# A change to a kernel

A Trainium2 kernel in raw Bass. Each change is traced through the code before it is run; then its result is given, and at the end why.

## The inputs

From the reference program:

~~~python
D_MODEL = 1024
BATCH = 1
SEQ = 256
DEPTH = 1
GDN_HEADS = 4
GDN_DK = 128
GDN_DV = 128
ML_HEADS = 4
ML_DK = 128
ML_DV = 128
CONV_WIDTH = 4
CHUNK = 64
GATE_SOFTCAP = 15.0
N_EXPERTS = 32
TOP_K = 4
D_EXPERT = 1024
SWIGLU_LIMIT = 7.0
SWIGLU_ALPHA = 1.702
EXPERT_BLOCK = 256
NORM_EPS = 1e-6
GDN_QK = GDN_HEADS * GDN_DK
GDN_V = GDN_HEADS * GDN_DV
ML_QK = ML_HEADS * ML_DK
ML_V = ML_HEADS * ML_DV
IN_WIDTHS = (GDN_QK, GDN_QK, GDN_V, GDN_V, GDN_HEADS, GDN_HEADS,
             ML_QK, ML_QK, ML_V, ML_V, ML_HEADS, ML_HEADS,
             D_MODEL, D_MODEL)
D_IN = sum(IN_WIDTHS)
SPLIT_POINTS = [int(s) for s in np.cumsum(IN_WIDTHS)[:-1]]
kernel_name = "hybrid_gdn_mlstm_moe_block"
~~~

The reference program's inputs, by name, type and shape:

~~~text
x: float32 [1, 256, 1024]
norm_mix: float32 [1, 1024]
w_in: float32 [1, 1024, 6160]
gdn_conv: float32 [1, 4, 1536]
gdn_a_log: float32 [1, 4]
gdn_dt_bias: float32 [1, 4]
gdn_norm: float32 [1, 128]
ml_conv: float32 [1, 4, 1024]
ml_b_i: float32 [1, 4]
ml_b_f: float32 [1, 4]
ml_norm: float32 [1, 512]
w_up_gdn: float32 [1, 512, 1024]
w_up_ml: float32 [1, 512, 1024]
w_out: float32 [1, 1024, 1024]
norm_ffn: float32 [1, 1024]
w_router: float32 [1, 1024, 32]
b_router: float32 [1, 32]
w_gate_up: float32 [1, 32, 1024, 2048]
b_gate_up: float32 [1, 32, 2048]
w_down: float32 [1, 32, 1024, 1024]
b_down: float32 [1, 32, 1024]
norm_final: float32 [1024]
~~~

## The kernel

This version passes the check below. Parts that the changes do not touch are left out, as marked.

~~~python
from contextlib import ExitStack
import concourse.bass as bass
from concourse import mybir
F32 = mybir.dt.float32
I32 = mybir.dt.int32
U32 = mybir.dt.uint32
ALU = mybir.AluOpType
ACT = mybir.ActivationFunctionType
AX = mybir.AxisListType
P = 128
GATE_SOFTCAP = 15.0
SWIGLU_LIMIT = 7.0
SWIGLU_ALPHA = 1.702
TOP_K = 4
NORM_EPS = 1e-6
# ... lines 16 to 21 stand in the diff
                  ml_b_i, ml_b_f, ml_norm, w_up_gdn, w_up_ml, w_out, norm_ffn, w_router,
                  b_router, w_gate_up, b_gate_up, w_down, b_down, norm_final, out):
    _, S, D = x.shape
    E = w_router.shape[2]
    FE = w_down.shape[2]
    H = gdn_a_log.shape[1]
    DH = gdn_norm.shape[1]
    T = S // P
    KC = D // P
# ... lines 31 to 37 stand in the diff
    c_ga = 4 * width
    c_gb = c_ga + H
    c_mq = c_gb + H
    c_mk, c_mv, c_mo = c_mq + width, c_mq + 2 * width, c_mq + 3 * width
    c_mi = c_mq + 4 * width
    c_gg = c_mi + 2 * H
    c_gm = c_gg + D
    PW = PIECE // KC
    in_cols = [c + PW * i for c, n in ((c_gq, 2), (c_gk, 2), (c_mq, 2), (c_mk, 2), (c_gv, 2), (c_mv, 2),
                                       (c_gz, 2), (c_mo, 2), (c_gg, 4), (c_gm, 4)) for i in range(n)]
    N_IN = len(in_cols)
    CONV_PIECES, NAT_FIRST, GATE_FIRST = 10, 10, 16
    UP_FIRST = N_IN
# ... lines 51 to 57 stand in the diff
        sems = {}
        def sem(name):
# ... lines 60 to 66 stand in the diff
        cvg = sb("cvg", [P, 3 * HC, S])
# ... lines 68 to 84 stand in the diff
        ub = lt[:, 2:4, :, :].rearrange("p h t i -> p (h t) i")
        st = ltm[:, 0:2, :, :].rearrange("p h t i -> p (h t) i")
        om = hn[:, 0, :].rearrange("p (t c) -> p t c", t=T)
        og = hn[:, 1, :].rearrange("p (t c) -> p t c", t=T)
        scr = cvm[:, 2 * HC - 2:2 * HC, :].rearrange("p a s -> p (a s)")
        ident = sb("ident", [P, P])
        triu = sb("triu", [P, P])
        striu = sb("striu", [P, P])
        ones = sb("ones", [P, P])
# ... lines 94 to 97 left out
        wsc = sb("wsc", [P, KC, 4 * H])
# ... lines 99 to 101 left out
        mnorm = sb("mnorm", [P, width])
        fnorm = sb("fnorm", [P, D])
        brt = sb("brt", [P, E])
        wr = sb("wr", [P, KC, E])
# ... lines 106 to 116 left out
        rows = sb("rows", [2 * H, S])
        arow = sb("arow", [H, S])
        cmrow = sb("cmrow", [H, S])
# ... lines 120 to 123 left out
        lg = sb("lg", [P, T, E])
# ... lines 125 to 127 left out
        g4 = sb("g4", [P, T, TOP_K])
        gsum = sb("gsum", [P, T])
        eiota = sb("eiota", [P, E])
        siota = sb("siota", [P, SLOTS])
# ... lines 132 to 144 stand in the diff
        B = [b[:, :] for b in bank] + [bank45[:, 0, :], bank45[:, 1, :], bank67[:, 0, :], bank67[:, 1, :]]
        onehot = decay[:, 0, :, :]
        weighted = decay[:, 1, :, :]
# ... lines 148 to 153 left out
        glu_u = cvm[:, 2:4, :].rearrange("p a s -> p (a s)")
        glu_s = cvm[:, 4:6, :].rearrange("p a s -> p (a s)")
        ysb = vb[:, :, :, :].rearrange("p h t i -> p (h t i)")
# ... lines 157 to 166 stand in the diff
        up_v = [w.rearrange("l (k p) c -> p (l k) c", p=P) for w in (w_up_ml, w_up_gdn)]
# ... lines 168 to 216 stand in the diff
        @block.gpsimd
        def _(pool):
            n = [0]
            def link(ins):
                n[0] += 1
                ins.then_inc(sem("pool_step"), 1)
                pool.wait_ge(sem("pool_step"), n[0])
            link(pool.memset(ident[:, :], 0.0))
            pool.affine_select(out=ident[:, :], in_=ident[:, :], compare_op=ALU.not_equal, fill=1.0, base=0,
                               pattern=[[-1, P]], channel_multiplier=1).then_inc(sem("ident_ready"), 1)
            link(pool.memset(ones[:, :], 1.0))
            pool.affine_select(out=triu[:, :], in_=ones[:, :], compare_op=ALU.is_ge, fill=0.0, base=0,
                               pattern=[[1, P]], channel_multiplier=-1).then_inc(sem("masks_ready"), 1)
            pool.affine_select(out=striu[:, :], in_=ones[:, :], compare_op=ALU.is_ge, fill=0.0, base=-1,
                               pattern=[[1, P]], channel_multiplier=-1).then_inc(sem("masks_ready"), 1)
            link(pool.memset(level[:, :, :], 0.0))
            for m, s in enumerate(LEVELS):
                v = level[:, m, :].rearrange("p (b h r) -> p b h r", h=2, r=s)[:, :, 1, :]
                link(pool.memset(v, -1.0))
                link(pool.affine_select(out=v, in_=v, compare_op=ALU.is_ge, fill=0.0, base=0,
                                        pattern=[[-2 * s, P // (2 * s)], [0, s]], channel_multiplier=1))
                pool.affine_select(out=v, in_=v, compare_op=ALU.is_ge, fill=0.0, base=s - 1,
                                   pattern=[[2 * s, P // (2 * s)], [0, s]],
                                   channel_multiplier=-1).then_inc(sem("levels_ready"), 1)
            pool.iota(eiota[:, :], [[1, E]], base=0, channel_multiplier=0,
                      allow_small_or_imprecise_dtypes=True).then_inc(sem("tables_ready"), 1)
# ... lines 243 to 254 stand in the diff
                dst = B[6 + j % 2]
                landed(pe, j)
                if 2 <= j <= CONV_PIECES + 1:
# ... lines 258 to 264 stand in the diff
                            lhs, rhs = hT[:, k, c * P:(c + 1) * P], w[:, k, :]
                        else:
                            lhs, rhs = w[:, k, c * P:(c + 1) * P], hT[:, k, :]
                        mm = pe.matmul(dst[:, c * S:(c + 1) * S], lhs, rhs, start=(k == 0), stop=(k == KC - 1))
                mm.then_inc(sem("piece_done"), 1)
            def transposes(src, banks, signal):
                for i, s in enumerate(src):
                    mm = pe.transpose(B[banks[i // 4]][:, (i % 4) * P:(i % 4 + 1) * P], s, ident[:, :])
                    if i % 4 == 3 or i == len(src) - 1:
# ... lines 274 to 289 left out
            pe.transpose(B[4][:, 0:96], prm[:, :], ident[0:96, 0:96]).then_inc(sem("prm_turned"), 1)
            for t in range(T):
                pe.wait_ge(sem("hn_ready"), t + 1)
                transposes([hn[:, t, k * P:(k + 1) * P] for k in range(KC)], [2 * t, 2 * t + 1], "h_turned")
            pe.wait_ge(sem("scal_loaded"), 32)
            pe.wait_ge(sem("hT_ready"), 2 * T)
            for t in range(T):
                for k in range(KC):
                    mm = pe.matmul(B[5][:, t * 4 * H:(t + 1) * 4 * H], hT[:, k, t * P:(t + 1) * P], wsc[:, k, :],
                                   start=(k == 0), stop=(k == KC - 1))
# ... lines 300 to 305 left out
            pe.matmul(B[5][:, 64 + 2 * H:64 + 4 * H], triu[:, :], g8[:, 1, :], start=True, stop=False,
                      skip_group_check=True)
            pe.matmul(B[5][:, 64 + 3 * H:64 + 4 * H], ones[:, :], g8[:, 0, H:2 * H], start=False, stop=True,
                      skip_group_check=True)
            pe.matmul(B[5][:, 96:96 + H], ones[:, :], g8[:, 0, 0:H], start=True, stop=True,
                      skip_group_check=True).then_inc(sem("cum_done"), 1)
            proj(2)
            pe.wait_ge(sem("row_source_ready"), 1)
            for t in range(T):
                pe.transpose(B[5][0:2 * H, 128 + t * P:128 + (t + 1) * P], rowsrc[:, t, :], ident[:, :])
            for t in range(T):
                mm = pe.transpose(B[4][0:H, 128 + t * P:128 + (t + 1) * P], acol[:, t, :], ident[:, :])
# ... lines 318 to 320 left out
            for i in range(HC):
                mm = pe.matmul(B[2 + i // 2][:, (i % 2) * S:(i % 2 + 1) * S], ones[:, :], attn[:, i, :, :],
# ... lines 323 to 325 left out
            for t in range(T):
                mm = pe.transpose(B[5][:, 480 + t * H:480 + (t + 1) * H], cmrow[:, t * P:(t + 1) * P], ident[0:H, 0:H])
            mm.then_inc(sem("runmax_turned"), 1)
            def spread(src, first, banks, signal):
                n = src.shape[0]
# ... lines 331 to 374 left out
            for h in range(H):
                pe.matmul(B[2 + h][:, 0:S], cvm[:, HC + h, 0:P], cvm[:, h, :], start=True, stop=True)
                pe.matmul(B[2 + h][:, S:S + P], cvm[:, HC + h, P:S], cvm[:, h, P:S], start=True,
# ... lines 378 to 383 left out
            pe.wait_ge(sem("conv_silu"), 3 * HC + 2 * HC)
            transposes([cvg[:, 2 * HC + h, t * P:(t + 1) * P] for h in range(H) for t in range(T)], (0, 1), "v_turned")
# ... lines 386 to 400 left out
            for t in range(T):
                for h in range(H):
                    for j in range(t + 1):
                        w = pt[:, h, t + j, :]
                        pe.matmul(B[2 + t][:, h * P:(h + 1) * P], w, mv_s[:, j, h * DH:(h + 1) * DH],
                                  start=(j == 0), stop=(j == t))
            for t in range(T):
                for h in range(H):
                    for j in range(t + 1):
                        mm = pe.matmul(B[4][:, t * H + h:t * H + h + 1], pt[:, h, t + j, :], ones[:, 0:1],
# ... lines 411 to 428 left out
            chunk_products(0, "u0_done", lambda h: (invT[:, h, 0, :], vb[:, h, 0, :]))
# ... lines 430 to 432 left out
            chunk_products(4, "o0_done", lambda h: (attn[:, h, 0, :], ua[:, h, :]))
            def lift(i):
                j = UP_FIRST + i
                landed(pe, j)
                if i == 0:
                    pe.wait_ge(sem("proj_taken"), N_IN - CONV_PIECES)
# ... lines 439 to 445 stand in the diff
                                       src[:, k, :], start=(k == 0), stop=(k == HC - 1))
                mm.then_inc(sem("piece_done"), 1)
            pe.wait_ge(sem("omT_ready"), 1)
# ... lines 449 to 454 left out
            chunk_products(0, "u1_done", lambda h: (invT[:, h, 1, :], ub[:, h, :]))
            pe.wait_ge(sem("u1_ready"), 1)
            pe.wait_ge(sem("omT_ready"), 1)
            chunk_products(2, "au_done", lambda h: (attn[:, h, 1, :], ua[:, h, :]))
            pe.wait_ge(sem("og_ready"), 1)
            transposes([og[:, t, h * P:(h + 1) * P] for h in range(H) for t in range(T)], (4, 5), "og_turned")
            pe.wait_ge(sem("ogT_ready"), 1)
            lift(2)
            lift(3)
            pe.wait_ge(sem("lift_taken"), 4)
# ... lines 465 to 471 stand in the diff
                            kk = 2 * i + k
                            mm = pe.matmul(B[2 * t + n], gate_g[:, kk, t * P:(t + 1) * P], w[:, k, n * HALF:(n + 1) * HALF],
                                           start=(kk == 0), stop=(kk == KC - 1))
                mm.then_inc(sem("piece_done"), 1)
            for t in range(T):
                pe.wait_ge(sem("h2_ready"), t + 1)
                transposes([hn[:, t, k * P:(k + 1) * P] for k in range(KC)], [4 + 2 * t, 5 + 2 * t], "h2_turned")
            pe.wait_ge(sem("h2T_ready"), 2 * T)
            pe.wait_ge(sem("tail_params"), 16 * 5)
            for k in range(KC):
                mm = pe.matmul(B[0][0:E, 0:S], wr[:, k, :], hT[:, k, :], start=(k == 0), stop=(k == KC - 1))
            mm.then_inc(sem("logitsT_done"), 1)
            pe.wait_ge(sem("logitsT_ready"), 1)
            for t in range(T):
                mm = pe.transpose(B[1][:, t * E:(t + 1) * E], eq_rows[:, t * P:(t + 1) * P], ident[0:E, 0:E])
            mm.then_inc(sem("logits_done"), 1)
# ... lines 488 to 497 stand in the diff
            mm.then_inc(sem("gates_turned"), 1)
            def gather(n):
                pe.wait_ge(sem("onehot_ready"), 2 * T * (n + 1) if isinstance(n, int) else n * (2 * T) + 2 * T)
                for b in range(2):
                    if isinstance(n, int):
# ... lines 503 to 505 left out
                    for k in range(KC // 2 * b, KC // 2 * (b + 1)):
# ... lines 507 to 510 left out
            def gate_up(n, e, local):
                pe.wait_ge(sem("xT_ready"), n * 2 + 2)
                pe.wait_ge(sem("picked_ready"), n * 2 + 2)
                if e == 0:
                    if not isinstance(n, int):
                        pe.wait_ge(sem("gu_taken"), n * 2)
                else:
                    pe.wait_ge(sem("gu_taken"), n * 2 + 1)
                for half in range(2):
                    for side in range(2):
                        at = side * FE + half * HALF
# ... lines 522 to 536 stand in the diff
                pe.wait_ge(sem("turned_copied"), n * 2)
                pe.wait_ge(sem("xT_ready"), n * 2)
                for i in range(0, 8, 2):
                    landed_in_pair(pe, n, local + i)
                    landed_in_pair(pe, n, local + i + 1)
                    for k in range(2):
                        block_ = i + k
                        col = (block_ % 4) * P + (block_ // 4) * SLOTS
# ... lines 545 to 551 stand in the diff
                                    mm.then_inc(sem("piece_done"), 1)
            def turn_act(n, e):
                pe.wait_ge(sem("act_ready"), n * 2 + (e + 1))
                for c in range(4):
                    mm = pe.transpose(B[6 + e][:, c * P:(c + 1) * P], act[:, e, c * P:(c + 1) * P], ident[:, :])
                mm.then_inc(sem("act_turned"), 1)
            def turn_weighted(n):
                pe.wait_ge(sem("weighted_ready"), n * (2 * T) + 2 * T)
                for t in range(T):
                    mm = pe.transpose(B[6][:, t * P:(t + 1) * P], weighted[:, t, :], ident[:, :])
                mm.then_inc(sem("weighted_turned"), 1)
            def scatter(n):
                pe.wait_ge(sem("y_copied"), n * 2)
                pe.wait_ge(sem("scat_ready"), n)
                for t in range(T):
                    for half in range(2):
                        mm = pe.matmul(B[2 * t + half], scat[:, t, :], ysb[:, half * HALF:(half + 1) * HALF],
# ... lines 569 to 585 stand in the diff
                pe.wait_ge(sem("onehot_ready"), n * (2 * T) + 4 * T)
                for b in (1, 0):
                    if b == 0:
                        pe.wait_ge(sem("turned_copied"), n * 2 + 1)
                    for k in range(KC // 2 * b, KC // 2 * (b + 1)):
# ... lines 591 to 593 left out
                    mm.then_inc(sem("gathered"), 1)
                pe.wait_ge(sem("xT_ready"), n * 2 + 3)
                turn_act(n, 1)
# ... lines 597 to 602 stand in the diff
                down(n, 8)
                gate_up(n, 1, 16)
# ... lines 605 to 608 left out
            pe.wait_ge(sem("scat_ready"), last)
            down(last, 0)
            pe.wait_ge(sem("y_copied"), last * 2)
            for t in range(T):
                for half in range(2):
                    mm = pe.matmul(B[2 * t + half], scat[:, t, :], ysb[:, half * HALF:(half + 1) * HALF],
                                   start=False, stop=True, skip_group_check=True)
            mm.then_inc(sem("sums_done"), 1)
        @block.vector
        def _(dve):
            steps = [0]
            def link(ins):
                steps[0] += 1
                ins.then_inc(sem("dve_step"), 1)
                dve.wait_ge(sem("dve_step"), steps[0])
            def signal(ins, name):
                ins.then_inc(sem(name), 1)
            def bc(ap, shape):
                return ap.to_broadcast(shape)
            dve.wait_ge(sem("x_squared"), T)
            link(dve.tensor_scalar(ss[:, 0:T], ss[:, 0:T], 1.0 / D, NORM_EPS, ALU.mult, ALU.add))
# ... lines 630 to 644 left out
            signal(dve.tensor_tensor(pre[:, :, :], B[5][:, 0:T * 4 * H].rearrange("p (t c) -> p t c", t=T),
                                     bc(sbias[:, :].unsqueeze(1), [P, T, 4 * H]), ALU.add), "pre_ready")
# ... lines 647 to 654 left out
            def conv(j):
                for c in range(2):
                    i = 2 * j + c
                    if i < 2 * HC:
                        dst, col, stride = cvg[:, i, :], i, 3 * HC
                    elif i < 4 * HC:
                        dst, col, stride = cvm[:, i - 2 * HC, :], 3 * HC * TAPS + i - 2 * HC, 2 * HC
                    else:
                        dst, col, stride = cvg[:, i - 2 * HC, :], i - 2 * HC, 3 * HC
                    src = B[6 + j % 2][:, c * S:(c + 1) * S]
# ... lines 665 to 723 left out
            for h in range(H):
                src = B[4 + h // 2][:, (h % 2) * S:(h % 2 + 1) * S]
# ... lines 726 to 832 left out
            dve.tensor_scalar(ss[:, :], ss[:, :], 1.0 / DH, NORM_EPS, ALU.mult, ALU.add).then_inc(sem("ml_ms_ready"), 1)
# ... lines 834 to 864 left out
            def merge_m(i):
                dve.wait_ge(sem("piece_done"), UP_FIRST + i + 1)
# ... lines 867 to 886 left out
            link(dve.tensor_tensor(og[:, 1, :], og[:, 1, :], B[2], ALU.add))
            for t in range(T):
                head_norm(og, scr, t, None, None, t * H)
            dve.tensor_scalar(ss[:, :], ss[:, :], 1.0 / DH, NORM_EPS, ALU.mult, ALU.add).then_inc(sem("gdn_ms_ready"), 1)
            dve.wait_ge(sem("gdn_root"), 1)
            link(dve.reciprocal(rstd[:, :], rstd[:, :]))
            for t in range(T):
                gated(og, t, bc(gnorm[:, :].unsqueeze(1), [P, H, DH]), z_s, "og_ready")
            for b in range(2):
                dve.wait_ge(sem("og_turned"), b + 1)
                ins = dve.tensor_copy(cvg[:, 2 * HC + 2 * b:2 * HC + 2 * b + 2, :].rearrange("p h i -> p (h i)"), B[4 + b])
# ... lines 898 to 901 left out
            for i in range(2):
                dve.wait_ge(sem("piece_done"), UP_FIRST + 2 + i + 1)
                for b in range(2):
                    at = slice(4 * i + 2 * b, 4 * i + 2 * b + 2)
                    v = gate_g[:, at, :].rearrange("p c s -> p (c s)")
                    link(dve.tensor_tensor(v, v, B[6 + b], ALU.mult))
                    ins = dve.tensor_tensor(v, v, gate_m[:, at, :].rearrange("p c s -> p (c s)"), ALU.add)
# ... lines 909 to 911 left out
            dve.wait_ge(sem("piece_done"), MOE_FIRST)
            for t in range(T):
                for n in range(2):
                    v = xs[:, t, n * HALF:(n + 1) * HALF]
                    ins = dve.tensor_tensor(v, v, B[2 * t + n], ALU.add)
# ... lines 917 to 920 left out
            dve.tensor_scalar(ss[:, 0:T], ss[:, 0:T], 1.0 / D, NORM_EPS, ALU.mult, ALU.add).then_inc(sem("ms2_ready"), 1)
# ... lines 922 to 932 left out
            dve.tensor_copy(eq_rows, B[0][0:E, 0:S]).then_inc(sem("logitsT_ready"), 1)
            dve.wait_ge(sem("logits_done"), 1)
            link(dve.tensor_tensor(lg[:, :, :], B[1][:, 0:T * E].rearrange("p (t e) -> p t e", t=T),
                                   bc(brt[:, :].unsqueeze(1), [P, T, E]), ALU.add))
            for t in range(T):
                link(dve.max(mx8[:, t, :], lg[:, t, :]))
                link(dve.max_index(ix8[:, t, :], mx8[:, t, :], lg[:, t, :]))
            link(dve.tensor_copy(ixf[:, :, :], ix8[:, :, :]))
            dve.tensor_tensor(g4[:, :, :], mx8[:, :, 0:TOP_K], bc(mx8[:, :, 0:1], [P, T, TOP_K]),
                              ALU.subtract).then_inc(sem("top_ready"), 1)
            dve.wait_ge(sem("tables_ready"), TABLES)
            for t in range(T):
# ... lines 945 to 951 stand in the diff
            link(dve.tensor_tensor(g4[:, :, :], g4[:, :, :], bc(gsum[:, :].unsqueeze(2), [P, T, TOP_K]), ALU.mult))
            for t in range(T):
                link(dve.tensor_tensor(eq[:, :, :], bc(eiota[:, :].unsqueeze(1), [P, TOP_K, E]),
# ... lines 955 to 978 stand in the diff
                        dve.tensor_scalar(onehot[:, t, e * SLOTS:(e + 1) * SLOTS], siota[:, :],
                                          posx[:, t, bass.ds(n * 2 + e, 1)], None,
                                          ALU.is_equal).then_inc(sem("onehot_ready"), 1)
            def make_weighted(n):
                for t in range(T):
                    for e in range(2):
                        dve.tensor_scalar(weighted[:, t, e * SLOTS:(e + 1) * SLOTS], siota[:, :],
                                          posx[:, t, bass.ds(n * 2 + e, 1)], gatex[:, t, bass.ds(n * 2 + e, 1)],
                                          ALU.is_equal, ALU.mult).then_inc(sem("weighted_ready"), 1)
            def make_picked(n):
                for e in range(2):
                    dve.tensor_copy(picked[:, e, :], bc(pick[:, bass.ds(n * 2 + e, 1)], [P, SLOTS])).then_inc(sem("picked_ready"), 1)
# ... lines 991 to 994 left out
            def glu(n, e, wait):
                wait()
                if not isinstance(n, int) or e:
# ... lines 998 to 1006 left out
                dve.scalar_tensor_tensor(out=glu_u, in0=glu_u, scalar=1.0, in1=glu_g, op0=ALU.add,
# ... lines 1008 to 1014 left out
            def pieces(n, local):
                return lambda: dve.wait_ge(sem("piece_done"), pieces_before(n, local))
            make_onehot(0)
            make_weighted(0)
            make_picked(0)
            take_xT(0, 0, 1)
# ... lines 1021 to 1031 stand in the diff
            take_scat(0)
            with dve.Fori(1, last) as n:
                dve.wait_ge(sem("gathered"), n * 2 + 2)
# ... lines 1035 to 1043 left out
            for t in range(T):
                for h in range(2):
                    v = xs[:, t, h * HALF:(h + 1) * HALF]
                    ins = dve.tensor_tensor(v, v, B[2 * t + h], ALU.add)
# ... lines 1048 to 1051 left out
            dve.tensor_scalar(ss[:, 0:T], ss[:, 0:T], 1.0 / D, NORM_EPS, ALU.mult, ALU.add).then_inc(sem("ms3_ready"), 1)
# ... lines 1053 to 1058 left out
        def _(se):
            rows_ = 0
            for src, name in ((gdn_conv, "l w (c p) -> (l w c) p"), (ml_conv, "l w (c p) -> (l w c) p"),
                              (norm_mix, "l (c p) -> (l c) p"), (norm_ffn, "l (c p) -> (l c) p")):
                v = src.rearrange(name, p=P)
                se.dma_start(prm[rows_:rows_ + v.shape[0], :], v).then_inc(sem("prm_loaded"), 16)
                rows_ += v.shape[0]
            se.dma_start(wsc[:, :, 0:2 * H], w_in_v[:, :, c_ga:c_ga + 2 * H]).then_inc(sem("scal_loaded"), 16)
            se.dma_start(wsc[:, :, 2 * H:4 * H], w_in_v[:, :, c_mi:c_mi + 2 * H]).then_inc(sem("scal_loaded"), 16)
            for at, src in ((sbias[:, 0:H], gdn_dt_bias), (sbias[:, 2 * H:3 * H], ml_b_i), (sbias[:, 3 * H:4 * H], ml_b_f),
                            (alog[:, :], gdn_a_log)):
                se.dma_start(at, src.rearrange("l c -> (l c)").partition_broadcast(P)).then_inc(sem("sbias_loaded"), 16)
# ... lines 1071 to 1076 left out
            se.dma_start(bgu[0:E, :], b_gate_up.rearrange("l e f -> (l e) f")).then_inc(sem("expert_bias"), 16)
# ... lines 1078 to 1092 left out
            def tap3(j):
                se.wait_ge(sem("piece_done"), j + 1)
                for c in range(2):
                    i = 2 * j + c
                    if i < 2 * HC:
                        dst, col, stride = cvg[:, i, :], i, 3 * HC
# ... lines 1099 to 1102 left out
                    at = col + (TAPS - 1) * stride
                    se.activation(dst, B[6 + j % 2][:, c * S:(c + 1) * S], ACT.Identity,
                                  scale=prmT[:, at:at + 1]).then_inc(sem("conv_tap3"), 1)
# ... lines 1106 to 1112 left out
            def square(first, n):
                se.wait_ge(sem("conv_silu"), first + HC)
# ... lines 1115 to 1136 left out
            square(HC, 2)
# ... lines 1138 to 1148 left out
            se.activation(pt[:, :, :, :].rearrange("p h b i -> p (h b i)"), pt[:, :, :, :].rearrange("p h b i -> p (h b i)"),
# ... lines 1150 to 1154 left out
            se.wait_ge(sem("conv_silu"), 4 * HC)
# ... lines 1156 to 1160 left out
            for j in range(CONV_PIECES, N_IN):
                se.wait_ge(sem("piece_done"), j + 1)
                if j < GATE_FIRST:
                    dst, func = ((mv_s, ACT.Identity), (z_s, ACT.Silu), (mo_s, ACT.Sigmoid))[(j - NAT_FIRST) // 2]
                    o = dst[:, :, (j % 2) * PW:(j % 2 + 1) * PW]
                    src = B[6 + j % 2].rearrange("p (t c) -> p t c", t=T)
                else:
                    i = j - GATE_FIRST
                    o = (gate_g if i < 4 else gate_m)[:, 2 * (i % 4):2 * (i % 4) + 2, :].rearrange("p c s -> p (c s)")
                    src, func = B[6 + j % 2], ACT.Sigmoid
                se.activation(o, src, func).then_inc(sem("proj_taken"), 1)
# ... lines 1172 to 1177 left out
            se.dma_start(bdn, b_down.rearrange("l e d -> (l e) d")).then_inc(sem("bdn_loaded"), 16)
# ... lines 1179 to 1183 left out
            def sigmoid(n, e):
                se.wait_ge(sem("glu_g_ready"), n * 2 + (e + 1))
                if isinstance(n, int):
                    if e:
                        se.wait_ge(sem("act_ready"), 1)
                else:
                    se.wait_ge(sem("act_ready"), n * 2 + e)
                se.activation(glu_s, glu_g, ACT.Sigmoid, scale=SWIGLU_ALPHA).then_inc(sem("glu_s_ready"), 1)
            def take_turned(n, e):
                se.wait_ge(sem("act_turned"), n * 2 + (e + 1))
                se.activation(actT[:, e, :], B[6 + e], ACT.Identity).then_inc(sem("turned_copied"), 1)
            def take_y(done):
# ... lines 1196 to 1207 stand in the diff
                sigmoid(n, 1)
                take_turned(n, 0)
                take_turned(n, 1)
            take_y(pieces_before(last, 8))
# ... lines 1212 to 1232 left out
~~~

## The check

Each version is built for the chip and then run in the instruction-level simulator with its race detector on. The run must end, and the outputs must be finite and agree with the reference within bounds. A version can fail by a data race, a semaphore race, a deadlock, NaN or inf, wrong values, a read of memory that it has not written, or a refusal by the build. The simulator fills memory that was never written with NaN and refuses most reads of bytes that still belong to an earlier tile.

## Change 1, to the kernel above

~~~diff
--- before.py
+++ after.py
@@ -16,6 +16,7 @@
 HALF = 512
 SLOTS = 64
 RING = 8
+EXPERT_RING = 12
 PIECE = 2048
 TAPS = 4
 def decoder_layer(nc, x, norm_mix, w_in, gdn_conv, gdn_a_log, gdn_dt_bias, gdn_norm, ml_conv,
@@ -31,7 +32,10 @@
     HC = H * DH // P
     assert DH == P and T == 2 and D == 1024 and FE == D and H == 4 and E == 32
     PAIRS = E // 2
-    ROUNDS = S // SLOTS
+    MORE = S // SLOTS - 1
+    EXTRA = 16
+    assert S * TOP_K // (SLOTS + 1) < EXTRA + 1 and EXTRA % 2 == 0
+    MOST_PAIRS = (E + EXTRA) // 2
     QS = float(DH) ** -0.5
     width = H * DH
     c_gq, c_gk, c_gv, c_gz = 0, width, 2 * width, 3 * width
@@ -51,7 +55,7 @@
     OUT_FIRST = UP_FIRST + 4
     MOE_FIRST = OUT_FIRST + 4
     PER_PAIR = 24
-    assert MOE_FIRST % RING == 0 and PER_PAIR % RING == 0
+    assert MOE_FIRST % RING == 0 and PER_PAIR % EXPERT_RING == 0
     with ExitStack() as ctx:
         def sb(name, shape, dt=F32):
             return ctx.enter_context(nc.sbuf_tensor(name, shape, dt))
@@ -60,7 +64,10 @@
             if name not in sems:
                 sems[name] = ctx.enter_context(nc.semaphore(name))
             return sems[name]
-        ring = sb("ring", [P, RING, PIECE])
+        ring = sb("ring", [P, EXPERT_RING, PIECE])
+        late = [ring[:, RING + i // 2, (i % 2) * T * width:(i % 2 + 1) * T * width] for i in range(8)]
+        rows4 = lambda v: v.rearrange("p (t c) -> p t c", t=T)
+        head4 = lambda v: v.rearrange("p (h t i) -> p h t i", h=H, t=T)
         xs = sb("xs", [P, T, D])
         hn = sb("hn", [P, T, D])
         hT = sb("hT", [P, KC, S])
@@ -68,17 +75,14 @@
         cvm = sb("cvm", [P, 2 * HC, S])
         gate_g = sb("gate_g", [P, KC, S])
         gate_m = sb("gate_m", [P, KC, S])
-        z_s = sb("z_s", [P, T, width])
-        mo_s = sb("mo_s", [P, T, width])
-        mv_s = sb("mv_s", [P, T, width])
+        z_s, mo_s, mv_s = rows4(late[0]), rows4(late[1]), rows4(late[2])
         decay = sb("decay", [P, H, T, P])
         pt = sb("pt", [P, H, 3, P])
-        lt = sb("lt", [P, H, T, P])
+        lt = head4(late[3])
         ltm = sb("ltm", [P, H, T, P])
-        inv = sb("inv", [P, H, T, P])
-        invT = sb("invT", [P, H, T, P])
-        t1 = sb("t1", [P, H, T, P])
-        attn = sb("attn", [P, H, T, P])
+        inv, invT = head4(late[4]), head4(late[5])
+        t1 = head4(late[6])
+        attn = head4(late[7])
         vb = sb("vb", [P, H, T, P])
         kd0 = sb("kd0", [P, H, P])
         ua = lt[:, 0:2, :, :].rearrange("p h t i -> p (h t) i")
@@ -132,13 +136,25 @@
         eq = sb("eq", [P, TOP_K, E])
         chosen = sb("chosen", [P, T, E])
         gates = sb("gates", [P, T, E])
-        gatesT = sb("gatesT", [E, S])
+        dead_pt = pt[:, :, :, :].rearrange("p h b i -> p (h b i)")
+        gatesT = dead_pt[0:E, 0:S]
         cnt = sb("cnt", [P, 4])
         n_pairs = sb("n_pairs", [P, 1], I32)
-        XCOLS = ROUNDS * E + 2
+        XCOLS = E + EXTRA + 2
         posx = sb("posx", [P, T, XCOLS])
         gatex = sb("gatex", [P, T, XCOLS])
         pick = sb("pick", [P, XCOLS])
+        ids = sb("ids", [1, XCOLS], I32)
+        ecol = sb("ecol", [P, 1])
+        rankT = dead_pt[0:E, S:2 * S]
+        again = sb("again", [E, MORE])
+        cntc = sb("cntc", [E, 1])
+        order = sb("order", [E, MORE])
+        totals = sb("totals", [P, MORE])
+        place = sb("place", [E, MORE, EXTRA])
+        placed = sb("placed", [E, EXTRA])
+        shift = sb("shift", [E, EXTRA])
+        half_n = sb("half_n", [P, EXTRA // 2])
         bank = [ctx.enter_context(nc.psum_tensor(f"bank{i}", [P, HALF], F32)) for i in range(4)]
         bank45 = ctx.enter_context(nc.psum_tensor("bank45", [P, 2, HALF], F32))
         bank67 = ctx.enter_context(nc.psum_tensor("bank67", [P, 2, HALF], F32))
@@ -157,10 +173,17 @@
         bdn = gate_m[0:E, KC // 2:KC, :].rearrange("p a s -> p (a s)")
         eq_rows = gate_m[0:E, 0, :]
         def landed(eng, j):
-            eng.wait_ge(sem(f"ring_full{j % RING if isinstance(j, int) else 0}"), 16 * (j // RING + 1))
+            eng.wait_ge(sem(f"ring_full{j % RING}"), 16 * (j // RING + 1))
+        BEFORE = MOE_FIRST // RING
+        def place_of(i):
+            return (RING + i) % EXPERT_RING
         def landed_in_pair(eng, n, local):
-            first = (MOE_FIRST + 2 * 8 - PER_PAIR) // RING
-            eng.wait_ge(sem(f"ring_full{local % RING}"), (n * (PER_PAIR // RING) + (first + local // RING + 1)) * 16)
+            i = local if isinstance(n, int) and n == 0 else local + 16 - PER_PAIR
+            s = place_of(i % EXPERT_RING)
+            eng.wait_ge(sem(f"ring_full{s}"),
+                        n * (PER_PAIR // EXPERT_RING * 16) + 16 * (i // EXPERT_RING + 1 + (BEFORE if s < RING else 0)))
+        def slot(n, local):
+            return place_of((local if isinstance(n, int) and n == 0 else local + 16 - PER_PAIR) % EXPERT_RING)
         def pieces_before(n, local):
             return n * PER_PAIR + (MOE_FIRST + 2 * 8 - PER_PAIR + local)
         w_in_v = w_in.rearrange("l (k p) c -> p (l k) c", p=P)
@@ -168,49 +191,58 @@
         out_v = w_out.rearrange("l (k p) c -> p (l k) c", p=P)
         gu_v = w_gate_up.rearrange("l e (k p) c -> (l e) p k c", p=P)
         dn_v = w_down.rearrange("l e (k p) c -> (l e) p k c", p=P)
-        def slot3(j, k):
-            return ring[:, j % RING, :].rearrange("p (k c) -> p k c", k=k)
+        def slot3(s, k):
+            return ring[:, s, :].rearrange("p (k c) -> p k c", k=k)
         block = ctx.enter_context(nc.Block())
         @block.sync
         def _(sp):
             sp.dma_start(xs[:, :, :], x.rearrange("b (t p) d -> p (b t) d", p=P)).then_inc(sem("x_loaded"), 16)
-            def put(j, local, src, k):
-                sp.dma_start(slot3(local, k), src).then_inc(sem(f"ring_full{local % RING}"), 16)
+            def put(s, src, k):
+                sp.dma_start(slot3(s, k), src).then_inc(sem(f"ring_full{s}"), 16)
             for j in range(MOE_FIRST):
                 if j >= RING:
                     sp.wait_ge(sem("piece_done"), j - RING + 1)
                 if j < N_IN:
-                    put(j, j, w_in_v[:, :, in_cols[j]:in_cols[j] + PW], KC)
+                    put(j % RING, w_in_v[:, :, in_cols[j]:in_cols[j] + PW], KC)
                 elif j < OUT_FIRST:
                     i = j - UP_FIRST
-                    put(j, j, up_v[i // 2][:, :, (i % 2) * HALF:(i % 2 + 1) * HALF], HC)
+                    put(j % RING, up_v[i // 2][:, :, (i % 2) * HALF:(i % 2 + 1) * HALF], HC)
                 else:
                     i = j - OUT_FIRST
-                    put(j, j, out_v[:, 2 * i:2 * i + 2, :], 2)
-            def gate_up(e, local, used):
+                    put(j % RING, out_v[:, 2 * i:2 * i + 2, :], 2)
+            def room(n, local):
+                if isinstance(n, int) and n == 0 and local < EXPERT_RING:
+                    if local < EXPERT_RING - RING:
+                        sp.wait_ge(sem("og_ready"), 1)
+                    else:
+                        sp.wait_ge(sem("piece_done"), MOE_FIRST - EXPERT_RING + local + 1)
+                else:
+                    sp.wait_ge(sem("piece_done"), pieces_before(n, local) - EXPERT_RING + 1)
+            def gate_up(n, e, local):
                 for k in range(KC):
-                    sp.wait_ge(sem("piece_done"), used(local + k))
-                    put(None, local + k, gu_v[bass.ds(e, 1), :, k, :].rearrange("e p c -> p e c"), 1)
-            def down(e0, local, used):
+                    room(n, local + k)
+                    put(slot(n, local + k), gu_v[bass.ds(e, 1), :, k, :].rearrange("e p c -> p e c"), 1)
+            def down(n, pair_of, local):
                 for i in range(8):
-                    sp.wait_ge(sem("piece_done"), used(local + i))
-                    put(None, local + i,
-                        dn_v[bass.ds(e0 + i % 2, 1), :, 2 * (i // 2):2 * (i // 2) + 2, :].rearrange("e p k c -> p (e k) c"), 2)
-            gate_up(0, 0, lambda l: MOE_FIRST + l - RING + 1)
-            gate_up(1, 8, lambda l: MOE_FIRST + l - RING + 1)
-            def pair(n, p, before):
-                used = lambda l: pieces_before(n, l) - RING + 1
-                gate_up(p * 2, 0, used)
-                down(before * 2, 8, used)
-                gate_up(p * 2 + 1, 16, used)
+                    room(n, local + i)
+                    put(slot(n, local + i),
+                        dn_v[bass.ds(pair_of[i % 2], 1), :, 2 * (i // 2):2 * (i // 2) + 2, :].rearrange("e p k c -> p (e k) c"), 2)
+            def item(i):
+                return sp.value_load(ids[0:1, bass.ds(i, 1)], min_val=0, max_val=E - 1)
+            gate_up(0, 0, 0)
+            gate_up(0, 1, 8)
             with sp.Fori(1, PAIRS) as n:
-                pair(n, n, n - 1)
-            sp.wait_ge(sem("n_pairs_ready"), 1)
-            last = sp.value_load(n_pairs[0:1, 0:1], min_val=PAIRS, max_val=PAIRS * ROUNDS)
+                gate_up(n, n * 2, 0)
+                down(n, (n * 2 - 2, n * 2 - 1), 8)
+                gate_up(n, n * 2 + 1, 16)
+            sp.wait_ge(sem("items_ready"), 1)
+            last = sp.value_load(n_pairs[0:1, 0:1], min_val=PAIRS, max_val=MOST_PAIRS)
             with sp.If(last > PAIRS):
                 with sp.Fori(PAIRS, last) as n:
-                    pair(n, n % PAIRS, (n - 1) % PAIRS)
-            down(2 * (PAIRS - 1), 0, lambda l: pieces_before(last, l) - RING + 1)
+                    gate_up(n, item(n * 2), 0)
+                    down(n, (item(n * 2 - 2), item(n * 2 - 1)), 8)
+                    gate_up(n, item(n * 2 + 1), 16)
+            down(last, (item(last * 2 - 2), item(last * 2 - 1)), 0)
             sp.wait_ge(sem("result_ready"), T)
             sp.dma_start(out.rearrange("b (t p) d -> p (b t) d", p=P), hn[:, :, :]).then_inc(sem("stored"), 16)
             sp.wait_ge(sem("stored"), 16)
@@ -243,12 +275,13 @@
             pool.iota(siota[:, :], [[1, SLOTS]], base=0, channel_multiplier=0,
                       allow_small_or_imprecise_dtypes=True).then_inc(sem("tables_ready"), 1)
             pool.wait_ge(sem("ident_ready"), 1)
-            for r in range(ROUNDS):
-                pool.tensor_copy(pick[:, r * E:(r + 1) * E], ident[:, 0:E]).then_inc(sem("tables_ready"), 1)
-            pool.memset(pick[:, ROUNDS * E:], 0.0).then_inc(sem("tables_ready"), 1)
+            pool.tensor_copy(pick[:, 0:E], ident[:, 0:E]).then_inc(sem("tables_ready"), 1)
+            pool.memset(pick[:, E:], 0.0).then_inc(sem("tables_ready"), 1)
+            pool.iota(ecol[:, :], [[1, 1]], base=0, channel_multiplier=1,
+                      allow_small_or_imprecise_dtypes=True).then_inc(sem("tables_ready"), 1)
             link(pool.memset(bgu[:, :], 0.0))
             pool.memset(prmT[:, 0:1], 0.0).then_inc(sem("bgu_zeroed"), 1)
-        TABLES = 2 + ROUNDS + 1
+        TABLES = 5
         @block.tensor
         def _(pe):
             def proj(j):
@@ -258,7 +291,7 @@
                     pe.wait_ge(sem("conv_done"), 2 * (j - 1))
                 if j >= CONV_PIECES + 2:
                     pe.wait_ge(sem("proj_taken"), j - 1 - CONV_PIECES)
-                w = slot3(j, KC)
+                w = slot3(j % RING, KC)
                 for c in range(2):
                     for k in range(KC):
                         if NAT_FIRST <= j < GATE_FIRST:
@@ -439,7 +472,7 @@
                 if i >= 1:
                     pe.wait_ge(sem("lift_taken"), i)
                 src = cvm[:, 0:HC, :] if i < 2 else cvg[:, 2 * HC:3 * HC, :]
-                w = slot3(j, HC)
+                w = slot3(j % RING, HC)
                 for c in range(4):
                     for k in range(HC):
                         mm = pe.matmul(B[6 + c // 2][:, (c % 2) * S:(c % 2 + 1) * S], w[:, k, c * P:(c + 1) * P],
@@ -465,7 +498,7 @@
             for i in range(4):
                 j = OUT_FIRST + i
                 landed(pe, j)
-                w = slot3(j, 2)
+                w = slot3(j % RING, 2)
                 for k in range(2):
                     for t in range(T):
                         for n in range(2):
@@ -488,10 +521,7 @@
             pe.wait_ge(sem("chosen_ready"), 1)
             pe.matmul(B[4][:, 0:E], striu[:, :], chosen[:, 0, :], start=True, stop=True)
             pe.matmul(B[4][:, E:2 * E], striu[:, :], chosen[:, 1, :], start=True, stop=False)
-            pe.matmul(B[4][:, E:2 * E], ones[:, :], chosen[:, 0, :], start=False, stop=True)
-            pe.matmul(B[4][:, 2 * E:3 * E], ones[:, :], chosen[:, 0, :], start=True, stop=False)
-            pe.matmul(B[4][:, 2 * E:3 * E], ones[:, :], chosen[:, 1, :], start=False,
-                      stop=True).then_inc(sem("ranks_done"), 1)
+            pe.matmul(B[4][:, E:2 * E], ones[:, :], chosen[:, 0, :], start=False, stop=True).then_inc(sem("ranks_done"), 1)
             pe.wait_ge(sem("gates_ready"), 1)
             for t in range(T):
                 mm = pe.transpose(B[5][0:E, t * P:(t + 1) * P], gates[:, t, :], ident[:, :])
@@ -522,15 +552,12 @@
                         pe.matmul(B[4 + half][side * SLOTS:(side + 1) * SLOTS, :], picked[:, e, :], bgu[:, at:at + HALF],
                                   start=True, stop=False, skip_group_check=True)
                 for k in range(KC):
-                    if isinstance(n, int):
-                        landed(pe, MOE_FIRST + local + k)
-                    else:
-                        landed_in_pair(pe, n, local + k)
+                    landed_in_pair(pe, n, local + k)
                     for half in range(2):
                         for side in range(2):
                             at = side * FE + half * HALF
                             mm = pe.matmul(B[4 + half][side * SLOTS:(side + 1) * SLOTS, :], xT[:, k, e * SLOTS:(e + 1) * SLOTS],
-                                           ring[:, (local + k) % RING, at:at + HALF], start=False, stop=(k == KC - 1),
+                                           ring[:, slot(n, local + k), at:at + HALF], start=False, stop=(k == KC - 1),
                                            skip_group_check=True)
                     mm.then_inc(sem("piece_done"), 1)
             def down(n, local):
@@ -545,7 +572,7 @@
                         for half in range(2):
                             for e in range(2):
                                 mm = pe.matmul(B[6 + half][e * SLOTS:(e + 1) * SLOTS, :], actT[:, e, col:col + SLOTS],
-                                               slot3(local + i + e, 2)[:, k, half * HALF:(half + 1) * HALF],
+                                               slot3(slot(n, local + i + e), 2)[:, k, half * HALF:(half + 1) * HALF],
                                                start=(i == 0 and k == 0), stop=(i == 6 and k == 1),
                                                skip_group_check=True)
                                 if k == 1 and half == 1:
@@ -569,17 +596,28 @@
                                        start=False, stop=False, skip_group_check=True)
                 mm.then_inc(sem("scattered"), 1)
             gather(0)
+            for t in range(T):
+                pe.transpose(B[1][0:E, t * P:(t + 1) * P], lg[:, t, :], ident[:, :])
+            for t in range(T):
+                mm = pe.matmul(B[0][0:E, 0:1], chosen[:, t, :], ones[:, 0:1], start=(t == 0), stop=(t == T - 1))
+            mm.then_inc(sem("counts_done"), 1)
+            pe.wait_ge(sem("expert_bias"), 16)
+            gate_up(0, 0, 0)
+            pe.wait_ge(sem("again_ready"), 1)
+            pe.matmul(B[0][0:E, 8:8 + MORE], striu[0:E, 0:E], again[:, :], start=True, stop=True)
+            pe.matmul(B[0][:, 16:16 + MORE], ones[0:E, :], again[:, :], start=True, stop=True).then_inc(sem("order_done"), 1)
+            gate_up(0, 1, 8)
+            pe.wait_ge(sem("placed_ready"), 1)
             pe.wait_ge(sem("gatesT_ready"), 1)
-            pe.wait_ge(sem("bdn_loaded"), 16)
-            for t in range(T):
-                for half in range(2):
-                    pe.matmul(B[2 * t + half], gatesT[:, t * P:(t + 1) * P], bdn[:, half * HALF:(half + 1) * HALF],
-                              start=True, stop=False, skip_group_check=True)
-            pe.wait_ge(sem("expert_bias"), 16)
-            pe.wait_ge(sem("n_pairs_ready"), 1)
-            last = pe.value_load(n_pairs[0:1, 0:1], min_val=PAIRS, max_val=PAIRS * ROUNDS)
-            gate_up(0, 0, 0)
-            gate_up(0, 1, 8)
+            for t in range(T):
+                pe.matmul(B[0][:, 32 + t * EXTRA:32 + (t + 1) * EXTRA], gatesT[:, t * P:(t + 1) * P], placed[:, :],
+                          start=True, stop=True)
+            for t in range(T):
+                pe.matmul(B[0][:, 64 + t * EXTRA:64 + (t + 1) * EXTRA], rankT[:, t * P:(t + 1) * P], placed[:, :],
+                          start=True, stop=False)
+                pe.matmul(B[0][:, 64 + t * EXTRA:64 + (t + 1) * EXTRA], ones[0:E, :], shift[:, :], start=False, stop=True)
+            pe.matmul(B[0][:, 96:96 + EXTRA], ecol[0:E, :].to_broadcast([E, P]), placed[:, :], start=True,
+                      stop=True).then_inc(sem("extra_done"), 1)
             turn_act(0, 0)
             pe.wait_ge(sem("turned_copied"), 1)
             def next_pair(n):
@@ -597,6 +635,13 @@
                 pe.wait_ge(sem("xT_ready"), n * 2 + 4)
                 turn_weighted(n)
             next_pair(0)
+            pe.wait_ge(sem("items_ready"), 1)
+            pe.wait_ge(sem("bdn_loaded"), 16)
+            for t in range(T):
+                for half in range(2):
+                    pe.matmul(B[2 * t + half], gatesT[:, t * P:(t + 1) * P], bdn[:, half * HALF:(half + 1) * HALF],
+                              start=True, stop=False, skip_group_check=True)
+            last = pe.value_load(n_pairs[0:1, 0:1], min_val=PAIRS, max_val=MOST_PAIRS)
             with pe.Fori(1, last) as n:
                 gate_up(n, 0, 0)
                 pe.wait_ge(sem("scat_ready"), n)
@@ -945,7 +990,7 @@
                 link(dve.tensor_tensor(eq[:, :, :], bc(eiota[:, :].unsqueeze(1), [P, TOP_K, E]),
                                        bc(ixf[:, t, 0:TOP_K].unsqueeze(2), [P, TOP_K, E]), ALU.is_equal))
                 link(dve.tensor_reduce(chosen[:, t, :], eq[:, :, :].rearrange("p j e -> p e j"), AX.X, ALU.add))
-            dve.memset(posx[:, :, ROUNDS * E:], -1.0).then_inc(sem("chosen_ready"), 1)
+            dve.memset(posx[:, :, E:], -1.0).then_inc(sem("chosen_ready"), 1)
             dve.wait_ge(sem("top_exp"), 1)
             link(dve.tensor_reduce(gsum[:, :], g4[:, :, :], AX.X, ALU.add))
             link(dve.reciprocal(gsum[:, :], gsum[:, :]))
@@ -955,24 +1000,14 @@
                                        bc(ixf[:, t, 0:TOP_K].unsqueeze(2), [P, TOP_K, E]), ALU.is_equal))
                 link(dve.tensor_tensor(eq[:, :, :], eq[:, :, :], bc(g4[:, t, :].unsqueeze(2), [P, TOP_K, E]), ALU.mult))
                 link(dve.tensor_reduce(gates[:, t, :], eq[:, :, :].rearrange("p j e -> p e j"), AX.X, ALU.add))
-            link(dve.memset(gatex[:, :, ROUNDS * E:], 0.0))
-            for r in range(ROUNDS):
-                ins = dve.tensor_copy(gatex[:, :, r * E:(r + 1) * E], gates[:, :, :])
-                if r < ROUNDS - 1:
-                    link(ins)
-            ins.then_inc(sem("gates_ready"), 1)
+            link(dve.memset(gatex[:, :, E:], 0.0))
+            dve.tensor_copy(gatex[:, :, 0:E], gates[:, :, :]).then_inc(sem("gates_ready"), 1)
             dve.wait_ge(sem("chosen_ready"), 1)
             dve.wait_ge(sem("ranks_done"), 1)
             link(dve.scalar_tensor_tensor(out=lg[:, :, :], in0=B[4][:, 0:T * E].rearrange("p (t e) -> p t e", t=T),
                                           scalar=1.0, in1=chosen[:, :, :], op0=ALU.add, op1=ALU.mult))
-            for r in range(ROUNDS):
-                link(dve.tensor_scalar(posx[:, :, r * E:(r + 1) * E], lg[:, :, :], -1.0 - r * SLOTS, None, ALU.add))
-            link(dve.tensor_reduce(cnt[:, 0:1], B[4][:, 2 * E:3 * E], AX.X, ALU.max))
-            for r in range(1, ROUNDS):
-                link(dve.tensor_scalar(cnt[:, r:r + 1], cnt[:, 0:1], float(r * SLOTS), None, ALU.is_gt))
-            link(dve.tensor_reduce(cnt[:, 0:1], cnt[:, 1:ROUNDS], AX.X, ALU.add))
-            dve.tensor_scalar(n_pairs[:, :], cnt[:, 0:1], float(PAIRS), float(PAIRS), ALU.mult,
-                              ALU.add).then_inc(sem("n_pairs_ready"), 1)
+            link(dve.tensor_scalar(posx[:, :, 0:E], lg[:, :, :], -1.0, None, ALU.add))
+            dve.wait_ge(sem("gates_ready"), 1)
             def make_onehot(n):
                 for t in range(T):
                     for e in range(2):
@@ -1021,11 +1056,47 @@
             take_xT(0, 1, 2)
             dve.wait_ge(sem("gates_turned"), 1)
             dve.tensor_copy(gatesT[:, :], B[5][0:E, 0:S]).then_inc(sem("gatesT_ready"), 1)
-            dve.wait_ge(sem("n_pairs_ready"), 1)
-            last = dve.value_load(n_pairs[0:1, 0:1], min_val=PAIRS, max_val=PAIRS * ROUNDS)
+            dve.wait_ge(sem("counts_done"), 1)
+            link(dve.tensor_copy(rankT[:, :], B[1][0:E, 0:S]))
+            link(dve.tensor_copy(cntc[:, :], B[0][0:E, 0:1]))
+            for r in range(MORE):
+                ins = dve.tensor_scalar(again[:, r:r + 1], cntc[:, :], float((r + 1) * SLOTS), None, ALU.is_gt)
+                if r < MORE - 1:
+                    link(ins)
+            ins.then_inc(sem("again_ready"), 1)
             make_onehot(1)
             glu(0, 0, lambda: dve.wait_ge(sem("piece_done"), MOE_FIRST + 8))
+            dve.wait_ge(sem("order_done"), 1)
+            link(dve.tensor_copy(order[:, :], B[0][0:E, 8:8 + MORE]))
+            link(dve.tensor_copy(totals[:, :], B[0][:, 16:16 + MORE]))
+            for r in range(MORE):
+                for q in range(r):
+                    link(dve.tensor_tensor(order[:, r:r + 1], order[:, r:r + 1], totals[0:E, q:q + 1], ALU.add))
+            for r in range(MORE):
+                link(dve.tensor_scalar(place[:, r, :], eiota[0:E, 0:EXTRA], order[:, r:r + 1], again[:, r:r + 1],
+                                       ALU.is_equal, ALU.mult))
+            link(dve.tensor_reduce(placed[:, :], place[:, :, :].rearrange("p r k -> p k r"), AX.X, ALU.add))
+            link(dve.tensor_scalar(shift[:, :], place[:, 0, :], -float(SLOTS), None, ALU.mult))
+            for r in range(1, MORE):
+                ins = dve.scalar_tensor_tensor(out=shift[:, :], in0=place[:, r, :], scalar=-float((r + 1) * SLOTS),
+                                               in1=shift[:, :], op0=ALU.mult, op1=ALU.add)
+                if r < MORE - 1:
+                    link(ins)
+            ins.then_inc(sem("placed_ready"), 1)
+            link(dve.tensor_reduce(cnt[:, 0:1], totals[:, :], AX.X, ALU.add))
+            link(dve.tensor_scalar(half_n[:, :], eiota[:, 0:EXTRA // 2], 2.0, cnt[:, 0:1], ALU.mult, ALU.is_lt))
+            link(dve.tensor_reduce(cnt[:, 1:2], half_n[:, :], AX.X, ALU.add))
+            link(dve.tensor_scalar(n_pairs[:, :], cnt[:, 1:2], float(PAIRS), None, ALU.add))
             glu(0, 1, lambda: dve.wait_ge(sem("piece_done"), MOE_FIRST + 16))
+            dve.wait_ge(sem("extra_done"), 1)
+            x3 = lambda at: B[0][:, at:at + T * EXTRA].rearrange("p (t k) -> p t k", t=T)
+            link(dve.tensor_copy(gatex[:, :, E:E + EXTRA], x3(32)))
+            link(dve.tensor_scalar(posx[:, :, E:E + EXTRA], x3(64), -1.0, None, ALU.add))
+            link(dve.tensor_copy(pick[0:E, E:E + EXTRA], placed[:, :]))
+            link(dve.tensor_copy(ids[:, 0:E], eiota[0:1, :]))
+            dve.tensor_copy(ids[:, E:E + EXTRA], B[0][0:1, 96:96 + EXTRA]).then_inc(sem("items_ready"), 1)
+            dve.wait_ge(sem("items_ready"), 1)
+            last = dve.value_load(n_pairs[0:1, 0:1], min_val=PAIRS, max_val=MOST_PAIRS)
             make_picked(1)
             take_xT(1, 1, 3)
             take_xT(1, 0, 4)
@@ -1196,12 +1267,12 @@
                 se.wait_ge(sem("piece_done"), done)
                 for half in range(2):
                     se.activation(ysb[:, half * HALF:(half + 1) * HALF], B[6 + half], ACT.Identity).then_inc(sem("y_copied"), 1)
-            se.wait_ge(sem("n_pairs_ready"), 1)
-            last = se.value_load(n_pairs[0:1, 0:1], min_val=PAIRS, max_val=PAIRS * ROUNDS)
             sigmoid(0, 0)
+            sigmoid(0, 1)
             take_turned(0, 0)
-            sigmoid(0, 1)
             take_turned(0, 1)
+            se.wait_ge(sem("items_ready"), 1)
+            last = se.value_load(n_pairs[0:1, 0:1], min_val=PAIRS, max_val=MOST_PAIRS)
             with se.Fori(1, last) as n:
                 sigmoid(n, 0)
                 take_y(pieces_before(n, 16))
~~~

### Trace

1. Hunks in order.
- Constants: `EXPERT_RING = 12` joins `RING = 8`; `ROUNDS` becomes `MORE` (3), with `EXTRA` (16) and `MOST_PAIRS` (24).
- SBUF: `ring` grows to 12 slots. `z_s, mo_s, mv_s, lt, inv, invT, t1, attn` become halves of slots 8 to 11. `gatesT` moves into `pt`, where `rankT` is new; `posx, gatex, pick` shrink to 50 columns; small tables such as `ids`, `ecol` and `place` are new.
- Helpers: `landed`, `place_of`, `landed_in_pair` and `slot` renumber the ring and the `ring_full` semaphores.
- SP queue: `put`, `room`, `gate_up`, `down` and `item` change; `ids` chooses the extra experts.
- Pool: `pick` is filled once, `ecol` is added, and `TABLES` is 5.
- PE: the slot lookups change; counts, order and extra matmuls go into banks 0 and 1, and the bias matmuls move after `next_pair(0)`.
- DVE: round tables are replaced by placement, `n_pairs` is computed later, and `items_ready` is new.
- ACT: the two sigmoids come first, and `n_pairs` is read later.

2. Space. Four slots of 2048 fp32 add 4 × 8192 = 32768 bytes per partition. Eight removed tensors of 1024 fp32 give back 8 × 4096 = 32768. `gatesT` and the narrower tables give back more than the small additions take, so growth is no concern.

3. Constants. `in_cols` has eight groups of 2 and two of 4, so `N_IN` = 24, `UP_FIRST` = 24, `OUT_FIRST` = 28 and `MOE_FIRST` = 32. `BEFORE` = 4, and 24 % 12 = 0 satisfies the new assert. `TABLES`: two iotas, one copy, one memset and one `ecol` iota make 5.

4. Aliased slots 8 to 11. Could expert piece 0 land on `z_s` while the second `gated(og, t, ..., z_s, "og_ready")` still reads it? The body of `gated` is left out. The unchanged PE code does `pe.wait_ge(sem("og_ready"), 1)` and then transposes `og[:, t, ...]` for both `t`, so that code treats value 1 as both halves finished; the increment itself is not printed. `ua` and `attn` are last read by PE for `au_done`, and `og` takes bank 2 in afterwards through `og[:, 1, :] += B[2]`; the wait on `au_done` lies in left-out lines. Nothing printed shows a fault here.

5. Steady-state ring numbering. For n = 1, local 0, absolute expert piece 16 is due. `i` = 0 + 16 − 24 = −8, −8 % 12 = 4, and `place_of(4)` = 0, matching (8 + 16) % 12 = 0. Slot 0 received pieces 0, 8, 16, 24 and then expert pieces 4 and 16, so 6 × 16 = 96 is due; the formula gives 32 + 16 × (−1 + 1 + 4) = 96. For the last down, `slot(last, 0)` takes the same branch since `last` is a register. The landing side counts correctly.

6. Release side, n ≥ 1. `pieces_before(n, local)` = 24n + 24 + local. The piece's global number is 32 + 24n − 8 + local, the same. Minus 12 plus 1 asks that the piece twelve back be consumed. For n = 1, local 0 that is 48 − 11 = 37: global piece 36, i.e. expert piece 4, the previous holder of slot 0. Right.

7. Release side, n = 0. `gate_up(0, 0, 0)` and `gate_up(0, 1, 8)` call `room(0, l)` for l = 0 to 15.
- l = 0 to 3 wait on `og_ready`, slots 8 to 11.
- l = 4 gives `piece_done` ≥ 32 − 12 + 4 + 1 = 25, slot 0, last used by piece 24. Right.
- l = 11 gives ≥ 32, slot 7, last used by piece 31. Right.
- l = 12 falls to the `else`, because `local < EXPERT_RING` is false.
What does the `else` give for n = 0? `pieces_before(0, 12)` = 0 + (32 + 16 − 24 + 12) = 36, and 36 − 12 + 1 = 25.

8. What is needed at l = 12? It goes to `slot(0, 12)` = `place_of(0)` = 8, the slot of expert piece 0, global number 32, so `piece_done` ≥ 33 is required. In pair 0 local numbers count from `MOE_FIRST` with no down among them; `pieces_before` assumes the eight-piece shift of pairs n ≥ 1. The wait is 8 too low. For l = 13, 14, 15 the code asks for 26, 27, 28 where 34, 35, 36 are due. The removed code passed `MOE_FIRST + l - RING + 1` explicitly for these pieces.

9. Does anything else hold SP back? The preceding put, l = 11, waited for 32, so the waits for 25 to 28 are already met and the DMAs go out at once. SP never waits on `ring_full8`. PE consumes piece 32 only in `gate_up(0, 0, 0)`, after the norm, router, top-k and `gather(0)`, and `piece_done` cannot reach 33 before that. Thus the second DMA into slot 8 is issued while piece 0 is unread.

10. Consequence. Two SP DMAs write `ring[:, 8, :]` with no wait between them; the Trainium skill states that DMAs on the same engine or queue are not ordered in completion, and that only the completion semaphore orders them. PE's read at `landed_in_pair(0, 0)`, waiting for `ring_full8` ≥ 16, is unordered with the write for piece 12 too. Slots 9, 10 and 11 fare alike.

11. Side effects. Both DMAs also increment `ring_full8`, so the wait for 16 can be met by either's increments: a semaphore fault from the same cause. Expert 0's first four row blocks would probably be replaced by blocks 4 to 7 of expert 1, giving wrong values if the run went on. No deadlock arises, since the count only comes early.

12. Remaining places. PE's `order_done` precedes `gate_up(0, 1, 8)`, and DVE reads it after `glu(0, 0)`; `placed_ready` comes before `glu(0, 1)` and `extra_done` after it, so no cycle appears. Banks 0 and 1 take the small results before the bias matmuls, which wait for `items_ready`, signalled after DVE's last read of bank 0. `rankT` and `gatesT` occupy partitions 0 to 31 at disjoint columns of `pt`. `ids` has its values before `items_ready`, and SP, PE and ACT wait for it before `value_load`. No printed operand is visibly illegal.

13. Ranking. The pair-0 release at locals 12 to 15 is certain on every schedule, since the required count cannot exist yet. Its first manifestation is the unordered double write of slot 8, before PE reaches the ambiguous semaphore wait and well before any output comparison. The forecast is a data race, with a semaphore race as the next likeliest label.

Verdict before the run: it fails with a data race (chance of passing: 4 in 100).

### Result

The version failed with a data race.

~~~text
RaceCondition: Single-core race (core 0)
WRITE(ring) without proper synchronization with prior op WRITE(ring) that updates ring_full8 to 16, but this WRITE only waited on ring_full8 >= 0. Both are SDMA packets (numbered per (queue, engine) ring, over the whole run, in the order their producers registered them): prior is packets on HWDGE queue of SP (qSPDynamicHW) engines 0,1,2,3,4,5,6,7,8,9,10,11,12,13,14,15 (#33 on engine 0); current is packets on HWDGE queue of SP (qSPDynamicHW) engines 0,1,2,3,4,5,6,7,8,9,10,11,12,13,14,15 (#45 on engine 0): same ring (engine 0), but no packet from #33 up to (not including) #45 carries DMB or WB,  [cut]
Prior Instruction I-110 :  SP DMACopy wait:S[og_ready]>=1 out=[dt.float32@ring_set+16384:[[24576, 128], [1, 2048]]] in=[dt.float32@in_w_gate_up_set:[[2048, 128], [1, 2048]]] queue=qSPDynamicHW mode=Copy oob_is_err=True cce_op=AluOpType.bypass single_packet=False ant_dge_precooked=True  update:S[ring_full8]+=16
Current Instruction I-134 :  SP DMACopy wait:S[piece_done]>=25 out=[dt.float32@ring_set+16384:[[24576, 128], [1, 2048]]] in=[dt.float32@in_w_gate_up_set+3145728:[[2048, 128], [1, 2048]]] queue=qSPDynamicHW mode=Copy oob_is_err=True cce_op=AluOpType.bypass single_packet=False ant_dge_precooked=True  update:S[ring_full8]+=16
~~~

## Trying a fix

Step 8 found it. The message's I-110 is expert piece 0, behind `og_ready`; I-134 is piece 12, behind `piece_done` 25 where 33 is due. Both write slot 8. `room` must use the pair-0 count for all sixteen locals, which also mends 13 to 15.

~~~diff
--- before.py
+++ after.py
@@ -212,5 +212,5 @@
                     put(j % RING, out_v[:, 2 * i:2 * i + 2, :], 2)
             def room(n, local):
-                if isinstance(n, int) and n == 0 and local < EXPERT_RING:
+                if isinstance(n, int) and n == 0:
                     if local < EXPERT_RING - RING:
                         sp.wait_ge(sem("og_ready"), 1)
~~~

Locals 12 to 15 now wait for `piece_done` 33 to 36, so PE has read pieces 0 to 3 and passed their `ring_full` waits before slots 8 to 11 are refilled. PE reaches those counts without needing pieces 12 to 15, so no cycle appears. Later pairs and space are untouched. The remaining risk is a second fault that the early stop hid, in the extra-expert tables or in unprinted readers of the aliased tensors. Chance of passing: 84 in 100.

The patched version failed with a data race.

~~~text
PsumBankConflict: PSUM bank conflict (core 0): PE WRITE(bank45) and the earlier DVE READ(bank45) both use PSUM bank 5, partitions 0-31, and nothing orders them: the earlier instruction is DVE instruction #273 and engine PE is only synchronized with DVE instructions through #272. Two engines may not access one 2048-byte PSUM bank within the same 32-partition quadrant at the same time, reads included and whether or not their bytes overlap (here partitions 0-31 on DVE and 0-63 on PE): the bank is one single-ported RAM per partition and the hardware does not arbitrate. On trn2 the NEFF runs to completion and NRT reports TRAINIUM_NC_ERROR_TYPE_PSUM_COLLISION (NRT_EXEC_COMPLETED_WITH_ERR, code 1004), a colliding read can return corrupted data and a colliding Activation or DVE write is mostly dropped; measured for every pairing of a PE write, an Activation read or write and a DVE read or write in one block, clean across quadrants and across banks. Order the two with a semaphore wait, or put them on different banks. (neuron-cc's scheduler fences such pairs, in a pass concourse does not run; 
~~~

### A second try, on top of the first

The slot 8 race is gone; a second fault that it hid now shows. The printed DVE read of bank 5 on partitions 0-31 here is the `gatesT` copy from `B[5][0:E, 0:S]`, likely #273: it directly follows the last `take_xT(0, 1, 2)`, whose signal `gate_up` awaits, which fits synchronization through #272. The PE write on partitions 0-63 is side 0 of the bias matmul in `gate_up(0, 0, 0)`, `B[4 + half]` at `half` 1. The change moved the wait on `gatesT_ready`, formerly ahead of `gate_up(0, 0, 0)`, behind `gate_up(0, 1, 8)`. PE must wait for the copy before its first write to bank 5. Waiting after `expert_bias` does that and leaves the counts in banks 0 and 1 early. Those banks' printed hand-overs use `again_ready`, `placed_ready` and `items_ready`.

~~~diff
--- before.py
+++ after.py
@@ -603,4 +603,5 @@
             mm.then_inc(sem("counts_done"), 1)
             pe.wait_ge(sem("expert_bias"), 16)
+            pe.wait_ge(sem("gatesT_ready"), 1)
             gate_up(0, 0, 0)
             pe.wait_ge(sem("again_ready"), 1)
~~~

DVE signals `gatesT_ready` from the copy itself, so bank 5 is free when PE passes the new wait. The copy needs only `gates_turned` and the earlier `take_xT` calls, all fed by PE work ahead of the wait, and PE signals `counts_done` before it, so no cycle arises. The later wait on the same count becomes redundant. What remains is a third fault in the extra-expert path, which neither run reached, or in left-out bank users. Chance of passing: 83 in 100.

The patched version passed the check.

The passing run bears out both waits together: the one on `gatesT_ready` was never tested without the `room` edit, and the patched version was not run on a chip. Naming #273 as the `gatesT` copy rested on the left-out body of `take_xT`. The patch cures both faults. It gives up PE's freedom to start `gate_up(0, 0, 0)` before that copy. The later wait on `gatesT_ready` can go.

## Why change 1 failed

The rule for the ring is the Trainium skill's: DMAs on one queue are not ordered in completion, so a refill needs a wait that implies the old piece has landed and been consumed. Before the change, `MOE_FIRST + l - RING + 1` gave that for every piece of pair 0.

The rule for bank 5 is the Trainium skill's on PSUM: two engines may not access one bank in the same 32-partition quadrant at once, whatever their bytes. Before the change, PE waited for `gatesT_ready` ahead of the expert matmuls.

A chip would be harmed by the ring fault: PE consumes piece 32 only after `gather(0)`, so piece 12 can overwrite slot 8 unread (not run).

The trace in hindsight. Steps 7 to 9 decided the first fault, and they hold. Its result confirms step 10's pair of writes on slot 8. Step 11's semaphore doubt and its replaced weights were not reached; the patched version's waits of 33 to 36 remove both. Step 4 rested on the left-out body of `gated`.

Step 12 looked at banks 0 and 1 and not at bank 5. It passed over the move of PE's `gatesT_ready` wait, which the run of the first try showed to be a second fault.

To carry over. When a ring is enlarged and its release count is split between a first trip and a formula for later trips, evaluate the count at the first reuse of each slot in the first trip and compare it with the number of the piece that last filled that slot. When a wait is moved later, check each read and write that it used to precede, for the PSUM bank as well as for the data.
